# A change to a kernel

A Trainium2 kernel in raw Bass. Each change is traced through the code before it is run; then its result is given, and at the end why.

## The inputs

From the reference program:

~~~python
D_MODEL = 1024
BATCH = 1
SEQ = 128
DEPTH = 2
DEC_BATCH = 1
DEC_SEQ = 128
PAST_LEN = 128
GRID_W = 64
HEAD_DIM = 64
ROPE_THETA = 10000.0
ROPE_FREQS = HEAD_DIM // 4
Q_BLOCK = 128
RMS_EPS = 1e-6
N_EVEN = (DEPTH + 1) // 2
N_ODD = DEPTH // 2
A_Q_HEADS = 8
A_KV_HEADS = 2
A_GROUP = A_Q_HEADS // A_KV_HEADS
B_HEADS = 4
B_V_DIM = 2 * HEAD_DIM
A_Q_W = A_Q_HEADS * HEAD_DIM
A_KV_W = A_KV_HEADS * HEAD_DIM
B_QK_W = B_HEADS * 2 * HEAD_DIM
B_V_W = B_HEADS * B_V_DIM
AB_IN = A_Q_W + 2 * A_KV_W + 2 * B_QK_W + B_V_W
AB_OUT = A_Q_W + B_V_W
AB_SPLITS = (A_Q_W, A_Q_W + A_KV_W, A_Q_W + 2 * A_KV_W, A_Q_W + 2 * A_KV_W + B_QK_W,
             A_Q_W + 2 * A_KV_W + 2 * B_QK_W)
C_HEADS = 16
C_WIDTH = C_HEADS * HEAD_DIM
NA_ROWS = 8
NA_COLS = 16
N_EXPERTS = 16
N_GROUPS = 4
EXPERTS_PER_GROUP = N_EXPERTS // N_GROUPS
TOP_K = 2
D_EXPERT = 1024
kernel_name = 'hybrid_diffusion_prefix_step'
F32 = jnp.float32
~~~

The reference program's inputs, by name, type and shape:

~~~text
x_prompt: float32 [1, 128, 1024]
x_sample: float32 [1, 128, 1024]
cache_a_k: float32 [1, 1, 128, 2, 64]
cache_a_v: float32 [1, 1, 128, 2, 64]
cache_b_k: float32 [1, 1, 128, 4, 2, 64]
cache_b_v: float32 [1, 1, 128, 4, 128]
cache_c_k: float32 [1, 1, 128, 16, 64]
cache_c_v: float32 [1, 1, 128, 16, 64]
c: float32 [1, 1024]
c_ctx: float32 [1024]
w_mod: float32 [2, 1024, 6144]
b_mod: float32 [2, 6144]
norm_mix: float32 [2, 1024]
norm_ffn: float32 [2, 1024]
w_in_ab: float32 [1, 1024, 2304]
w_out_ab: float32 [1, 1024, 1024]
a_q_norm: float32 [1, 64]
a_k_norm: float32 [1, 64]
b_q_norm: float32 [1, 64]
b_k_norm: float32 [1, 64]
lam_q1: float32 [1, 64]
lam_k1: float32 [1, 64]
lam_q2: float32 [1, 64]
lam_k2: float32 [1, 64]
b_subln: float32 [1, 128]
w_in_c: float32 [1, 1024, 3072]
w_out_c: float32 [1, 1024, 1024]
c_q_norm: float32 [1, 64]
c_k_norm: float32 [1, 64]
c_rpb: float32 [1, 16, 15, 31]
w_router: float32 [1024, 16]
b_router: float32 [16]
w_gate: float32 [2, 16, 1024, 1024]
w_up: float32 [2, 16, 1024, 1024]
w_down: float32 [2, 16, 1024, 1024]
~~~

## The kernel

This version passes the check below. Parts that the changes do not touch are left out, as marked.

~~~python
import numpy as np
import concourse.bass as bass
from concourse import mybir
from contextlib import ExitStack
F32 = mybir.dt.float32
I32 = mybir.dt.int32
ALU = mybir.AluOpType
ACT = mybir.ActivationFunctionType
AX = mybir.AxisListType
D = 1024
P = 128
DC = D // P
TT = 2
# ... lines 14 to 25 left out
UC = 512
SLOTS = 6
CAP = 64
ROUNDS_MAX = TT * P // CAP
PAIRS = NE // 2
MOE_UNITS = 12
GC = 4 * UC
AHEAD = 4
OUTSIDE = AHEAD + 7
SHIFT = 3
LAST_PIECES = [(6, 0, 2), (6, 2, 4), (8, 0, 2), (8, 2, 4), (10, 0, 2), (10, 2, 3), (10, 3, 4)]
CONST = {}
_at = 0
for _name, _n in (("ident", P), ("mhalf", HD),
                  ("upper", P), ("ones", P), ("iota", CAP), ("iota1", CAP), ("selg", 8),
                  ("neg", P), ("low4", 16), ("cos", HD), ("ssin", HD), ("thr", ROUNDS_MAX - 1),
                  ("before", ROUNDS_MAX * NE)):
    CONST[_name] = (_at, _n)
    _at += _n
NCONST = _at
NFIRST = CONST["upper"][0]
def constants():
    c = np.zeros((P, NCONST), np.float32)
    def block(name):
        at, n = CONST[name]
        return c[:, at:at + n]
    row, lane = np.arange(P)[:, None], np.arange(P)[None, :]
    block("ident")[:] = row == lane
    block("upper")[:] = row < lane
    block("ones")[:] = 1.0
    block("iota")[:] = np.arange(CAP)[None, :]
    block("iota1")[:] = 1.0 + np.arange(CAP)[None, :]
    for j in range(4):
        for t in range(TT):
            block("selg")[:, 2 * j + t] = (np.arange(P) == 32 * j + t) | (np.arange(P) == 32 * j + 2)
    block("mhalf")[:] = -0.5
    col = np.arange(P) % GRID_W
    first = np.clip(col - NA_COLS // 2, 0, GRID_W - NA_COLS)
    inside = (col[None, :] >= first[:, None]) & (col[None, :] < first[:, None] + NA_COLS)
    block("neg")[:] = np.where(inside, 0.0, MASKED)
    block("low4")[:] = (np.arange(4)[None, :] < np.arange(4)[:, None]).reshape(1, 16)
    freq = 10000.0 ** (-np.arange(16, dtype=np.float32) / np.float32(16))
    for half, pos in enumerate((np.arange(P) // GRID_W, np.arange(P) % GRID_W)):
        angle = pos.astype(np.float32)[:, None] * freq.astype(np.float32)[None, :]
        for part, sign in ((0, -1.0), (1, 1.0)):
            at = half * 32 + part * 16
            block("cos")[:, at:at + 16] = np.cos(angle)
            block("ssin")[:, at:at + 16] = sign * np.sin(angle)
    block("before")[:] = -1.0 - CAP * np.repeat(np.arange(ROUNDS_MAX), NE)[None, :]
    block("thr")[:] = CAP * np.arange(1, ROUNDS_MAX)[None, :]
    return c
NORMED = {0: [(0, 8, 0), (512, 2, 1), (768, 8, 2), (1280, 8, 3)], 1: [(0, 16, 4), (1024, 16, 5)]}
SPANS = {0: [(0, 640), (768, 1792)], 1: [(0, 2048)]}
SQUARED = {0: 1792, 1: 2048}
ROPED = [(0, 10), (768, 16)]
QKV_COLS = {0: AB_IN, 1: 3 * C_W}
IN_UNITS = {l: -(-QKV_COLS[l] // UC) for l in QKV_COLS}
Q_CHUNKS = {0: [0, 768], 1: [0, 512]}
O_COLS = {0: [0, 768], 1: [0, 512]}
K_JOBS = {(0, 0): 2, (0, 1): 3, (1, 0): 2, (1, 1): 4}
BATCHES = 4
TURNS = 2 * BATCHES
ORDER = {0: (2, 3, 0, 1), 1: (0, 1, 2, 3)}
def turn(l, j):
    return (1 if j < BATCHES else 0), ORDER[l][j % BATCHES]
FILL = {
    0: {"front": [("in", 0, 1), ("hT", 0, 0), ("in", 1, 1), ("in", 2, 1), ("in", 3, 1)],
        "head": [("mod", 0, 1, 0), ("in", 4, 1), ("mod", 0, 1, 1), ("in", 0, 0), ("mod", 0, 1, 2), ("in", 1, 0)],
        "keys": [("mod", 0, 1, 3), ("in", 2, 0)],
        "scores": [("mod", 0, 2, 0), ("in", 3, 0), ("mod", 0, 2, 1)],
        0: [("in", 4, 0), ("modT", 1)],
        1: [("T", 0), ("mod", 0, 2, 2), ("mod", 0, 2, 3)],
        2: [("modT", 2), ("mod", 1, 0, 0), ("mod", 1, 0, 1)],
        3: [("mod", 1, 0, 2), ("oT", 1), ("mod", 1, 0, 3)],
        4: [("wo", 0, 1), ("nextT", 0)],
        5: [("wo", 1, 1)],
        (6,): [("mod", 1, 1, 0)],
        6: [("oT", 0)],
        (7,): [("mod", 1, 1, 1)],
        7: [("hT", 1, 1), ("wo", 0, 0), ("rt", 1), ("hk", 1), ("woh", 0), ("woh", 1), ("rc",), ("xT",), ("mod", 1, 1, 2),
            ("rt", 0), ("hT", 1, 0), ("mod", 1, 1, 3), ("hk", 0), ("pos",), ("nextT", 1)]},
# ... lines 107 to 117 stand in the diff
        (7,): [("modT", 2)],
        7: [("hT", 1, 1), ("wo", 0, 0), ("hk", 1), ("woh", 0), ("woh", 1), ("rt", 1), ("xT",),
            ("rt", 0), ("hT", 1, 0), ("hk", 0), ("pos",)]}}
def banks_of(l, item):
    kind, rest = item[0], item[1:]
    if kind == "mod":
        return []
    if kind == "in":
        return [("qkv", l) + rest]
    if kind == "nextT":
        return [("modT", 1) + rest]
    if kind == "T":
        return [("T", l, rest[0], i) for i in range(2 + K_JOBS[l, rest[0]])]
    if kind == "hT":
        return [("hT", l) + rest + (h,) for h in range(2)]
    if kind == "xT":
        return [("xT", l, h) for h in range(2)]
    if kind == "hk":
        return [("hk", l, rest[0], h) for h in range(2)]
    if kind == "rt":
        return [("rt", l, rest[0])]
    if kind == "pos":
        return [("pos", l), ("count", l)]
    return [(kind, l) + rest]
def dense_units(l):
    inputs, out = [("in", l, u) for u in range(IN_UNITS[l])], [("out", l, u) for u in range(2)]
    mods = lambda l, g: [("mod", l, g, k) for k in range(4)]
    if l == 0:
        return mods(0, 0) + inputs + mods(0, 1) + mods(0, 2) + mods(1, 0) + out + mods(1, 1)
    scales = mods(1, 2)
    return inputs + scales[0:2] + out + scales[2:4]
def points(l):
    return ["front", "head", "keys", "scores"] + [p for j in range(TURNS) for p in ((j,), j)]
def released(l):
    order = [("mod", 0, 0, k) for k in range(4)] if l == 0 else []
    for point in points(l):
        for item in FILL[l].get(point, []):
            if item[0] == "mod":
                order.append(item)
            elif item == ("woh", 1):
                order.append(("out", l, 1))
            elif item[0] in ("in", "wo") and item[2] == 0:
                order.append(("in" if item[0] == "in" else "out", l, item[1]))
    return order
EMPTIED_BY = {"vecT": "dve", "bT": "dve", "modT": "dve", "T": "act", "S": "act", "PT": "act",
              "O": "dve", "oT": "act", "wo": "dve", "woh": "dve", "hk": "act", "rc": "dve", "pos": "dve", "count": "dve"}
APART = ("in", 0, 4)
def ring_units(l):
    return [u for u in dense_units(l) if u != APART]
def pt_jobs(l, t, b):
    return 2 if t == 1 and (l == 1 or b < 2) else 1
def squared_cols(l, u):
    return max(0, min(UC, SQUARED[l] - u * UC))
def psum_jobs():
    names = [("vecT",), ("bT",)]
    for l in range(LAYERS):
        def add(*items):
            for item in items:
                names.extend(banks_of(l, item))
        add(("hT", 0, 1))
        if l == 0:
            add(("modT", 0))
        add(*FILL[l]["front"])
        add(*FILL[l]["head"])
        add(("T", 1))
        add(*FILL[l]["keys"])
        for j in range(2):
            add(*[("S",) + turn(l, j) + (e,) for e in range(2)])
        add(*FILL[l]["scores"])
        for j in range(TURNS):
            t, b = turn(l, j)
            add(*[("PT", t, b, k) for k in range(pt_jobs(l, t, b))])
            if j + 2 < TURNS:
                add(*[("S",) + turn(l, j + 2) + (e,) for e in range(2)])
            add(*FILL[l].get((j,), []))
            add(("O", t, b))
            add(*FILL[l].get(j, []))
        names.append(None)
    def engine(name):
        kind = name[0]
# ... lines 198 to 203 left out
        if kind == "qkv":
# ... lines 205 to 208 left out
def build(nc, a):
    ctx = ExitStack()
    with ctx:
# ... lines 212 to 269 left out
        qkv = [work[:, 3072 * t:3072 * (t + 1)] for t in range(TT)]
# ... lines 271 to 376 left out
        scored, heads = [("S", 0) + turn(0, 3) + (e,) for e in range(2)], [("T", 0, 0, i) for i in range(2 + K_JOBS[0, 0])]
# ... lines 378 to 387 left out
        mods_used = {u: i + 1 for i, u in enumerate(u for l in range(LAYERS) for u in released(l) if u[0] == "mod")}
# ... lines 389 to 402 left out
        projected = [("qkv", l, u, t) for l in range(LAYERS)
                     for name, _ in jobs if name[0:2] == ("qkv", l) for u, t in [name[2:]] if squared_cols(l, u)]
# ... lines 405 to 422 left out
        def read_at(unit):
            if unit[0] == "mod":
# ... lines 425 to 427 left out
            return filled, fill(("qkv", l, u, 0) if kind == "in" else ("woh", l, 1) if u else ("wo", l, 0, 0))
        def emptied_by(name):
            return emptied[engine_of[name]], done_at[name]
# ... lines 431 to 450 left out
        def _(sp):
            def load(g):
                u, slot = units[g], dense_slot(g)
                if u[0] == "mod":
# ... lines 455 to 459 left out
            def experts(l):
# ... lines 461 to 547 left out
                sp.wait_ge(*emptied_by(("wo", l, 1, 1)))
# ... lines 549 to 556 left out
                for k in range(free, SLOTS):
                    load_first(k)
                    if free_order[l][k - SLOTS] == ("out", l, 0):
# ... lines 560 to 564 left out
                        sp.wait_ge(*emptied_by(("woh", l, 1)))
# ... lines 566 to 579 left out
                for n in (1, 2):
                    for k in range(2 * l if n == 1 else 0, MOE_UNITS):
                        if (n, k) == (1, SLOTS):
                            load_where_kept()
                        elif ring_turn(n, k) is None:
# ... lines 585 to 633 left out
        def _(pool):
# ... lines 635 to 644 left out
            pool.wait_ge(filled, fill(("qkv", 0, 1, 1)))
# ... lines 646 to 664 left out
            def spread_gates(l):
# ... lines 666 to 668 left out
                if l == 1:
                    pool.wait_ge(x_ready, 8)
                    pool.wait_ge(filled, fill(("S", 1) + turn(1, BATCHES - 1) + (1,)))
# ... lines 672 to 675 left out
            for l in range(LAYERS):
                if l == 1:
                    power("norm", 1, 0, 1)
                    power("norm", 1, 0, 0)
                    pool.wait_ge(filled, fill(("qkv", 1, 0, 1)))
# ... lines 681 to 684 left out
                    pool.wait_ge(filled, fill(("qkv", 1, 1, 1)))
# ... lines 686 to 695 left out
                pool.wait_ge(*emptied_by(("qkv", l, IN_UNITS[l] - 1, 0)))
# ... lines 697 to 700 left out
                for name, at, n in outs:
                    pool.dma_start(a[name], qkv[0][:, at:at + n]).then_inc(out_kv[l], 16)
# ... lines 703 to 712 left out
        def _(pe):
            order = iter(range(len(jobs)))
            def bank_free(name):
                k = number[name]
                assert k == next(order), name
                if k >= 7 and k not in after_loop:
                    pe.wait_ge(*emptied_by(jobs[k - 7][0]))
# ... lines 720 to 730 left out
            def mod(l, group, k):
                halves = (l, group, k) == (0, 0, 3)
                w = rows2[3 if halves else arrived(("mod", l, group, k))]
# ... lines 734 to 770 left out
            def project(l, u, t):
                if ("in", l, u) == APART:
                    pe.wait_ge(gbuf_unit_loaded, 16)
                    w = in_gbuf
                else:
                    w = ring[arrived(("in", l, u))]
                n = unit_cols(("in", l, u))
                b = bank_free(("qkv", l, u, t))
                first = (u, t) == (0, 1)
                for h in range(2):
                    if not first:
                        pe.wait_ge(*emptied_by(("hT", l, 0, t, h)))
                for i in range(DC):
                    c = 4 * ((i + 1) % 2) + i // 2
                    if first and i < 6:
                        pe.wait_ge(chunk_ready[("dve", "act")[i % 2]], 3 * l + i // 2 + 1)
                    elif first:
                        pe.wait_ge(*emptied_by(("hT", l, 0, t, (i + 1) % 2)))
                    ins = pe.matmul(b[:, 0:n], hT[:, c, t * P:(t + 1) * P], w[:, c, 0:n], start=i == 0, stop=i == DC - 1)
                ins.then_inc(filled, 1)
            def out_project(l, u, t):
                w = ring[arrived(("out", l, u))]
                b = bank_free(("wo", l, u, t))
                pe.wait_ge(*emptied_by(("O", l, t, ORDER[l][-1])))
                if l == 0:
                    pe.wait_ge(*emptied_by(("oT", 0, t)))
                for c in range(DC):
                    ins = pe.matmul(b[:, :], oT(l, t, c), w[:, c, :], start=c == 0, stop=c == DC - 1)
                ins.then_inc(filled, 1)
            def last_out(l, half):
                w, n = ring[arrived(("out", l, 1))], UC // 2
                b = bank_free(("woh", l, half))
                for c in range(DC):
                    ins = pe.matmul(b[:, 0:n], oT(l, 0, c), w[:, c, half * n:(half + 1) * n], start=c == 0, stop=c == DC - 1)
                ins.then_inc(filled, 1)
            def outputs_transposed(l, t):
                pe.wait_ge(o_ready, 2 - t)
                transposes(("oT", l, t), [qkv[t][:, 768 + i * P:768 + (i + 1) * P] for i in range(4)])
            def heads_transposed(l, t):
                pe.wait_ge(normed, 2 * l + 2 - t)
                if t == 1:
                    pe.wait_ge(ld_cache[l], 16 * (4 if l == 0 else 2))
                X = qkv[t]
                chunk = lambda base, at: base[:, at:at + P]
                parts = [[chunk(X, at + i * P) for i in range(4)] for at in Q_CHUNKS[l]]
                if l == 0:
                    parts += [([chunk(cache, 0)] if t else []) + [chunk(X, 512)], [chunk(X, 1280 + i * P) for i in range(4)]]
                    if t:
                        parts += [[chunk(cache, 256 + i * P) for i in range(4)]]
                else:
                    parts += [[chunk(X, 1024 + (4 * h + i) * P) for i in range(4)] for h in range(2)]
                    if t:
                        parts += [[chunk(cache, (4 * h + i) * P) for i in range(4)] for h in range(2)]
                for i, p in enumerate(parts):
                    transposes(("T", l, t, i), p)
            def scores(l, j):
                t, b = turn(l, j)
                if j % BATCHES == 0:
                    for i in range(2 + K_JOBS[l, t]):
                        pe.wait_ge(*emptied_by(("T", l, t, i)))
                nk = P * (1 + t)
                banks = [bank_free(("S", l, t, b, e)) for e in range(2)]
                for i in range(2):
                    for e in range(2):
                        h = 4 * b + 2 * i + e
                        kc = h // 2 if l == 1 else (h // 4 if h < 8 else 2 + (h - 8) // 2)
                        rows = slice(64 * e, 64 * e + 64)
                        ins = pe.matmul(banks[e][:, i * nk:(i + 1) * nk], QT[rows, h // 2, :], KT[rows, kc, 0:nk],
                                        start=True, stop=True, tile_position=(64 * e, 0))
                        if i == 1:
                            ins.then_inc(filled, 1)
            def probs_transposed(l, j):
                t, b = turn(l, j)
                pe.wait_ge(shared, l * TURNS + j + 1)
                heads = range(2) if l == 0 and b >= 2 else range(4)
                chunks = [(kc, h) for kc in range(1 + t) for h in heads]
                per = len(chunks) // pt_jobs(l, t, b)
                for k in range(pt_jobs(l, t, b)):
                    transposes(("PT", l, t, b, k), [PR[:, j % 2, h, kc * P:(kc + 1) * P] for kc, h in chunks[k * per:(k + 1) * per]])
            def values(l, j):
                t, b = turn(l, j)
                X, pt = qkv[t], PTs[:, j % 2]
# ... lines 853 to 860 stand in the diff
                    for h in range(2):
                        at = P * (2 * (b - 2) + h)
                        for kc in range(1 + t):
                            ins = pe.matmul(ob[:, h * P:(h + 1) * P], pt[:, 2 * kc + h, :], keys(kc, 1792 + at, 768 + at, P),
                                            start=kc == 0, stop=kc == t)
                elif l == 0:
                    for kc in range(1 + t):
                        for e in range(2):
                            ins = pe.matmul(ob[64 * e:64 * e + 64, 0:2 * P], keys(kc, 640 + HD * b, 128 + HD * b, HD),
                                            pt[:, 4 * kc + 2 * e:4 * kc + 2 * e + 2, :], start=kc == 0, stop=kc == t,
                                            tile_position=(0, 64 * e))
                else:
                    for i in range(2):
                        for kc in range(1 + t):
                            for e in range(2):
                                at = HD * (4 * b + 2 * i + e)
                                ins = pe.matmul(ob[64 * e:64 * e + 64, i * P:(i + 1) * P], keys(kc, 2 * C_W + at, C_W + at, HD),
                                                pt[:, 4 * kc + 2 * e + i, :], start=kc == 0, stop=kc == t,
                                                tile_position=(0, 64 * e))
                ins.then_inc(filled, 1)
            def logits(l, t):
                if t == 0:
                    pe.wait_ge(router_scaled, l + 1)
                pe.wait_ge(ld_router, 32)
                b = bank_free(("rt", l, t))
                for c in range(DC):
                    if c % 4 == 0:
                        pe.wait_ge(*emptied_by(("hT", l, 1, 1, c // 4) if t else ("xT", l, c // 4)))
                    ins = pe.matmul(b[:, 0:NE], hT[:, c, t * P:(t + 1) * P], (wr if t else wr0)[:, c, :], start=c == 0, stop=c == DC - 1)
                ins.then_inc(filled, 1)
                if (l, t) == (1, 0):
                    keep_busy(2)
            def token_rows(l, t):
                for h in range(2):
                    if (l, t, h) == (1, 0, 1):
                        keep_busy(4)
                    pe.wait_ge(*emptied_by(("hT", l, 1, t, h)))
                    transposes(("hk", l, t, h), [hT[:, 4 * h + i, t * P:(t + 1) * P] for i in range(4)])
            def shift_logits(l):
                pe.wait_ge(*emptied_by(("modT", l, 1)))
                pe.wait_ge(ld_router, 32)
                b = bank_free(("rc", 0)) if l == 0 else sums_bank
                for c in range(DC):
                    ins = pe.matmul(b[:, 0:NE], modc[:, l, 2, 0, c:c + 1].to_broadcast([P, P]), wr[:, c, :], start=c == 0, stop=c == DC - 1)
                ins.then_inc(filled if l == 0 else shift_ready, 1)
            def rows_transposed(l):
                pe.wait_ge(x_ready, 8 * l + 4)
                for h in range(2):
                    transposes(("xT", l, h), [channels(x[:, 0, :], 4 * h + i) for i in range(4)])
                if l == 1:
                    pe.wait_ge(mod_emptied, 6)
                    keep_busy(2)
            def positions(l):
                pe.wait_ge(ld_const, 16)
                pe.wait_ge(mask_ready, l + 1)
                b = bank_free(("pos", l))
                pe.matmul(b[:, 0:16], K("upper"), chosen[:, 0, :], start=True, stop=True)
                pe.matmul(b[:, 16:32], K("upper"), chosen[:, 1, :], start=True, stop=False)
                pe.matmul(b[:, 16:32], K("ones"), chosen[:, 0, :], start=False, stop=True).then_inc(filled, 1)
                b = bank_free(("count", l))
                pe.matmul(b[:, 0:16], K("ones"), chosen[:, 0, :], start=True, stop=False)
                pe.matmul(b[:, 0:16], K("ones"), chosen[:, 1, :], start=False, stop=True).then_inc(filled, 1)
            def meanwhile(l, point):
                job = {"in": project, "modT": mod_transposed, "wo": out_project, "rt": logits, "hk": token_rows,
                       "oT": outputs_transposed, "hT": norm, "T": heads_transposed, "pos": positions, "woh": last_out}
                for item in FILL[l].get(point, []):
                    if item[0] == "mod":
                        mod(*item[1:])
                    elif item[0] == "nextT":
                        mod_transposed(1, item[1])
                    elif item[0] in ("rc", "xT"):
                        {"rc": shift_logits, "xT": rows_transposed}[item[0]](l)
                    else:
                        job[item[0]](l, *item[1:])
            def attention(l):
                meanwhile(l, "head")
                heads_transposed(l, 1)
                meanwhile(l, "keys")
                scores(l, 0)
                scores(l, 1)
                meanwhile(l, "scores")
                for j in range(TURNS):
                    probs_transposed(l, j)
                    if j + 2 < TURNS:
                        scores(l, j + 2)
# ... lines 946 to 948 left out
            def experts(l):
# ... lines 950 to 971 left out
                def product(n, k, banks, lhs, ready, half_done=None):
# ... lines 973 to 977 left out
                    for e in range(2):
                        if apart[e]:
                            pe.wait_ge(m["kept_loaded1" if n else f"kept_loaded{e}"], 16 * (KEPT_LOADS[1, l] + KEPT_AGAIN if n else KEPT_LOADS[e, l]))
                        elif slots[e] is None:
# ... lines 982 to 1055 left out
                pe.wait_ge(*emptied_by(before[0]))
                for t in range(TT):
                    for h in range(2):
                        pe.wait_ge(*emptied_by(("hk", l, t, h)))
# ... lines 1060 to 1065 left out
                def pair(n, final=False):
# ... lines 1067 to 1073 left out
                    if isinstance(n, int) and n == 0:
                        for name in behind:
                            pe.wait_ge(*emptied_by(name))
                        gather(0, (1,))
                    elif not final:
# ... lines 1079 to 1123 left out
            for k in range(4):
                mod(0, 0, k)
# ... lines 1126 to 1134 left out
        def _(act):
# ... lines 1136 to 1141 left out
            def mod(l, group):
# ... lines 1143 to 1188 left out
            def project(l, u, t):
                name, n, m = ("qkv", l, u, t), unit_cols(("in", l, u)), squared_cols(l, u)
                b = bank_of(name)
                act.wait_ge(filled, fill(name))
                ins = act.activation(qkv[t][:, u * UC:u * UC + n], b[:, 0:n], ACT.Copy)
# ... lines 1194 to 1199 left out
            def heads_transposed(l, t):
                own = P * t
                for i in range(2 + K_JOBS[l, t]):
                    name = ("T", l, t, i)
# ... lines 1204 to 1207 left out
                    elif l == 1:
                        at = 0 if i >= 4 else own
                        dst = KT[:, 4 * (i % 2):4 * (i % 2) + 4, at:at + P]
                    elif i == 2:
# ... lines 1212 to 1247 left out
            def meanwhile(l, point):
                for item in FILL[l].get(point, []):
                    if item[0] == "in" and engine_of[("qkv", l) + item[1:]] == "act" or item[0] == "in" and squared_cols(l, item[1]):
                        project(l, *item[1:])
                    elif item[0] == "mod" and item[3] == 3:
                        mod(*item[1:3])
                    elif item[0] in ("oT", "hT") or item[0] == "T" and l == 1:
                        {"oT": outputs_transposed, "hT": modulate, "T": heads_transposed}[item[0]](l, *item[1:])
            def attention(l):
# ... lines 1257 to 1261 left out
                meanwhile(l, "scores")
# ... lines 1263 to 1323 left out
            act.wait_ge(*emptied_by(("vecT",)))
            act.activation(sig[:, :], vT[:, 0:16], ACT.Sigmoid).then_inc(sig_ready, 1)
            for l in range(LAYERS):
                norm(l, 0, 1)
                if l == 0:
                    mod(0, 0)
# ... lines 1330 to 1346 left out
                if l == 0:
                    mod(1, 1)
# ... lines 1349 to 1351 left out
        def _(dve):
# ... lines 1353 to 1362 left out
            def mod(l, group):
# ... lines 1364 to 1383 left out
                if group != 1:
                    dve.wait_ge(*emptied_by(name))
# ... lines 1386 to 1424 left out
            def largest_logit(l, t):
                name = ("rt", l, t)
                dve.wait_ge(filled, fill(name))
                if t == 0:
                    dve.wait_ge(*(emptied_by(("rc", 0)) if l == 0 else (shift_taken, 1)))
                    dve.scalar_tensor_tensor(out=lg[:, :], in0=bank_of(name)[:, 0:NE], scalar=ss[:, 0:1], in1=rc[:, :],
                                             op0=ALU.mult, op1=ALU.add).then_inc(emptied["dve"], 1)
                    dve.wait_ge(*emptied_by(name))
                then(dve.tensor_reduce(st2[:, t:t + 1], bank_of(name)[:, 0:NE] if t else lg[:, :], AX.X, ALU.max))
                dve.tensor_scalar(st2[:, t:t + 1], st2[:, t:t + 1], -1.0, None, ALU.mult).then_inc(logit_max, 1)
            def project(l, u, t):
                name, n, m = ("qkv", l, u, t), unit_cols(("in", l, u)), squared_cols(l, u)
# ... lines 1437 to 1441 left out
                elif t == 1:
                    dve.wait_ge(filled, fill(name))
                    dve.tensor_copy(qkv[1][:, u * UC:u * UC + n], bank_of(name)[:, 0:n]).then_inc(emptied["dve"], 1)
            def heads_of(t, lo, n):
                return qkv[t][:, lo:lo + n * HD].rearrange("p (h d) -> p h d", d=HD)
            def qk_asked(l, t):
                dve.wait_ge(*emptied_by(("qkv", l, 3, t)))
# ... lines 1449 to 1463 left out
            def rotate():
                dve.wait_ge(ld_const, 16)
                ssin = K("ssin").rearrange("p (a b f) -> p a b f", a=2, b=2)
                for lo, n in ROPED:
                    v, w = (z[:, lo:lo + n * HD].rearrange("p (h a b f) -> p h a b f", a=2, b=2, f=16) for z in (qkv[1], rot))
# ... lines 1469 to 1476 left out
                for lo, n in ROPED:
                    cols = slice(lo, lo + n * HD)
                    ins = dve.tensor_tensor(qkv[1][:, cols], qkv[1][:, cols], rot[:, cols], ALU.add)
# ... lines 1480 to 1485 left out
            def maxima(l, j):
                t, b = turn(l, j)
                nk = P * (1 + t)
                if j >= 2:
                    dve.wait_ge(*emptied_by(("S", l) + turn(l, j - 2) + (1,)))
# ... lines 1491 to 1506 left out
            def shares(l, j):
                t, b = turn(l, j)
                nk, s, r = P * (1 + t), j % 2, rinv[:, j % 2, :]
                dve.wait_ge(*emptied_by(("S", l, t, b, 1)))
# ... lines 1511 to 1523 left out
            def outputs(l, j):
# ... lines 1525 to 1528 left out
                dst = qkv[t][:, at:at + 256] if l == 0 and b >= 2 else oT(l, t, 2 * b, 2)
                dve.tensor_copy(dst, bank_of(name)[:, 0:256]).then_inc(emptied["dve"], 1)
            def sub_asked(t):
                v = qkv[t][:, 768:1280].rearrange("p (h d) -> p h d", h=4)
                w = qkv[t][:, 0:512].rearrange("p (h d) -> p h d", h=4)
                dve.wait_ge(*emptied_by(("O", 0, t, 3)))
# ... lines 1535 to 1537 left out
            def sub_norm(t):
                v = qkv[t][:, 768:1280].rearrange("p (h d) -> p h d", h=4)
# ... lines 1540 to 1542 left out
            def out_project(l, u, t):
# ... lines 1544 to 1547 left out
                dve.wait_ge(*emptied_by(name))
                dve.tensor_tensor(x[:, t, cols], x[:, t, cols], tmp[:, k % 2, :], ALU.add).then_inc(x_ready, 1)
            def last_out(l):
                n = UC // 2
                for half in range(2):
# ... lines 1553 to 1555 left out
                    dve.wait_ge(*emptied_by(name))
                    ins = dve.tensor_tensor(x[:, 0, cols], x[:, 0, cols], tmp[:, 1, half * n:(half + 1) * n], ALU.add)
                ins.then_inc(x_ready, 1)
            def meanwhile(l, point):
                for item in FILL[l].get(point, []):
                    if item[0] in ("in", "modT", "wo", "hT"):
                        {"in": project, "modT": mod, "wo": out_project, "hT": modulate}[item[0]](l, *item[1:])
                    elif item[0] == "nextT":
                        mod(1, item[1])
            def attention(l):
# ... lines 1566 to 1572 left out
                meanwhile(l, "scores")
# ... lines 1574 to 1604 left out
            def router(l):
                flat = lambda v: v[:, :, :].rearrange("p t e -> p (t e)")
                per_token = lambda v: v.unsqueeze(2).to_broadcast([P, TT, NE])
                for t in (1, 0):
                    dve.wait_ge(*(emptied_by(("rt", l, 1)) if t else (prompt_scored, l + 1)))
# ... lines 1610 to 1636 left out
                dve.wait_ge(*emptied_by(name))
            def slots(l):
# ... lines 1639 to 1643 left out
                dve.wait_ge(*emptied_by(name))
                for t in range(TT):
                    ins = dve.tensor_tensor(table(slot_t, t), by_rounds(slot_of[:, t, :]), K("before").rearrange("p (r e) -> p r e", e=NE), ALU.add)
# ... lines 1647 to 1652 left out
            def experts(l):
# ... lines 1654 to 1674 left out
                def hidden(n, h):
# ... lines 1676 to 1679 left out
                    elif isinstance(n, int) and n == 0:
# ... lines 1681 to 1731 left out
                if l == 0:
                    mod(1, 1)
# ... lines 1734 to 1769 left out
            for l in range(LAYERS):
                if l == 0:
                    norm_asked(0, 0, 1)
                    normed_rows(0, 0, 1)
                    mod(0, 0)
# ... lines 1775 to 1829 left out
~~~

## The check

Each version is built for the chip and then run in the instruction-level simulator with its race detector on. The run must end, and the outputs must be finite and agree with the reference within bounds. A version can fail by a data race, a semaphore race, a deadlock, NaN or inf, wrong values, a read of memory that it has not written, or a refusal by the build. The simulator fills memory that was never written with NaN and refuses most reads of bytes that still belong to an earlier tile.

## Change 1, to the kernel above

~~~diff
--- before.py
+++ after.py
@@ -107,11 +107,11 @@
     1: {"front": [("in", 0, 1), ("hT", 0, 0), ("in", 1, 1), ("in", 2, 1), ("in", 3, 1)],
         "head": [("in", 0, 0), ("in", 1, 0)],
         "keys": [("in", 2, 0), ("in", 3, 0)],
-        "scores": [("in", 4, 1), ("in", 5, 1)],
-        0: [("in", 4, 0)],
-        1: [("T", 0), ("mod", 1, 2, 0), ("in", 5, 0)],
-        2: [("mod", 1, 2, 1)],
-        3: [("mod", 1, 2, 2)],
+        "scores": [("in", 4, 1), ("in", 4, 0)],
+        0: [("mod", 1, 2, 0), ("in", 5, 1)],
+        1: [("T", 0), ("mod", 1, 2, 1), ("in", 5, 0)],
+        2: [("mod", 1, 2, 2)],
+        3: [],
         4: [("wo", 0, 1)],
         5: [("wo", 1, 1)],
         (6,): [("mod", 1, 2, 3)],
@@ -853,8 +853,10 @@
                 ob = bank_free(("O", l, t, b))
                 for k in range(pt_jobs(l, t, b)):
                     pe.wait_ge(*emptied_by(("PT", l, t, b, k)))
-                if j % BATCHES == 0:
-                    pe.wait_ge(*emptied_by(("qkv", l, IN_UNITS[l] - 1, t)))
+                if l == 0 and j % BATCHES == 0:
+                    pe.wait_ge(*emptied_by(("qkv", 0, 4, t)))
+                elif l == 1 and b % 2 == 0:
+                    pe.wait_ge(*emptied_by(("qkv", 1, 4 + b // 2, t)))
                 def keys(kc, own, kept, width):
                     return cache[:, kept:kept + width] if kc < t else X[:, own:own + width]
                 if l == 0 and b >= 2:
~~~

### Trace

1. Hunks in order.
- `FILL[1]`: ("in",5,1) leaves "scores" for point 0. ("in",4,0) leaves point 0 for "scores". mod(1,2,0), mod(1,2,1) and mod(1,2,2) each come one point earlier, and point 3 becomes empty. This touches the PSUM job order, the weight slots, the `emptied` counts and `qkv[t][:,2048:3072]`.
- `values`: the single wait on the last unit becomes ("qkv",0,4,t) for layer 0 at j%4==0, and ("qkv",1,4+b//2,t) for layer 1 at even b.

2. Does layer 0 keep its wait? AB_IN = 512 + 256 + 1024 + 512 = 2304, and ceil(2304/512) = 5, so `IN_UNITS[0] - 1` is 4. The name is the same.

3. Does each layer 1 turn wait for the V columns it reads? The operand is `X[:, own:own + width]` with own = `2 * C_W + at` and at = 64*(4b+2i+e).
- b=0 reads 2048..2303 and b=1 reads 2304..2559. Both lie in unit 4 (2048..2559).
- b=2 reads 2560..2815 and b=3 reads 2816..3071. Both lie in unit 5.
- `ORDER[1]` is (0,1,2,3), so j=0 waits for (1,4,1), j=2 for (1,5,1), j=4 for (1,4,0) and j=6 for (1,5,0).
- The odd b values follow on the same PE queue, behind a wait already passed for the same unit.
The cache part (kc<t) is not produced by these units. Every own column is covered.

4. Are those units projected before the wait that needs them? ("in",5,1) runs at point 0, after values(1,0). The first wait on it in `values` is in values(1,2), two turns later. ("in",5,0) stays at point 1 and is needed at j=6. ("in",4,0) moves to "scores" and is needed at j=4. No wait comes before its own producer in PE order.

5. PSUM ring, numbered from the first S job of layer 1.
- S(0) = 0,1; S(1) = 2,3; qkv(4,1) = 4; qkv(4,0) = 5.
- PT(0) = 6,7; S(2) = 8,9; O(0) = 10; qkv(5,1) = 11.
- PT(1) = 12,13; S(3) = 14,15; O(1) = 16; T(0) = 17..20; qkv(5,0) = 21.
Before the change, job 5 was (5,1) and job 11 was (4,0), so only these two swap and all other numbers stand. PE calls `bank_free` in this same order: "scores" fill, then PT, S, O and the fill of j. The `k == next(order)` assertion therefore holds. Nothing is double booked.

6. Could the swap close a cycle? Job 11 waits for job 4, the DVE or ACT copy of (4,1), which needs only its `filled` count and the work ahead of it on that engine. Job 12 waits for job 5, (4,0), whose drain needs only its fill and the work ahead of it on that engine. Job 18 waits for job 11, (5,1). By then PE has issued O(1) and S(3), so DVE work on turns 0, 1 and the maxima of 3 has its inputs. The loop bodies of ACT and DVE in `attention` are left out, but no printed wait ties the drain of 11 to job 18 or later.

7. Which engine drains the moved units, and does its order match the counts? `squared_cols(1, 4)` is max(0, 2048-2048) = 0, and unit 5 gives 0 too. The DVE `project` copies in `elif t == 1`, which points to DVE for t=1 and ACT for t=0. ACT thus gains a job in layer 1 "scores". The table lists S(0), S(1) before it, and the relevant ACT lines are left out. Layer 0 puts ("in",3,0) at the same point, with 256 squared columns, so `meanwhile` makes ACT run `project` there as well. The ACT routine is generic in l, but the exact count of the new job cannot be confirmed from the printed lines.

8. Pool sends `qkv[0]` out after `emptied_by(("qkv", l, IN_UNITS[l] - 1, 0))`, which is (5,0). (4,0) is now drained earlier than before and still ahead of (5,0). If both are ACT jobs, strict FIFO plus the later count covers both.

9. Weight slots. The old release order is in0..in3, in4, m0, in5, m1, m2, m3, out0, out1; the new one is in0..in3, in4, m0, m1, in5, m2, m3, out0, out1. The loads are in0..in5, m0, m1, out0, out1, m2, m3.
- m0 takes the slot of in0, m1 of in1, out0 of in2, out1 of in3, m2 of in4, m3 of m0.
- PE uses m0 at point 0 (in0 released in "head"), m1 at point 1, m2 at point 2 (in4 released in "scores"), and m3 at (6,) (m0 released at point 0).
No load waits for a release behind its own use. Use out of load order was already present, since the old m2 ran before out0. `released` reads the new FILL, so the expert loads see m1 and in5 exchanged, each through its own `read_at`. The reuse follows the table.

10. The mod counter. `mods_used` counts mods in release order, still m0, m1, m2, m3. In ACT's `meanwhile`, `mod` triggers only on `item[3] == 3`, which did not move. mod has no job in the seven-bank ring (`banks_of` returns []). The previous group (1,1) was handled in layer 0's experts, so starting group 2 one turn earlier meets no group still open. PE's mod wait itself is left out.

11. Does late ("in",5,1) read a source something now overwrites? It reads `hT[:, c, P:2P]`. Between "scores" and point 0, DVE's `outputs(1, 0)` writes `oT(1, 1, 0, 2)`. If oT for layer 1 shared bytes with the t=1 half of hT, that write would race with job 11. The definition of oT is left out, so this stays open. The printed modulation order, hT(1,1) before wo(0,0), fits either placement. No printed line shows an alias.

12. Is the destination, `qkv[1][:, 2560:3072]`, used by anybody between the old and new place? The layer 1 transposes read columns 0..2047, the norms stop at 2048, and values for b=0,1 stop at 2559. First use is values(1,2), behind its wait.

13. Weighing. Column ranges, producers, ring numbers and slot releases all agree. The riskiest new access is values(1,2) reading `qkv[1][:, 2560:2816]`, and it is closed by `pe.wait_ge(*emptied_by(("qkv", 1, 4 + b // 2, t)))` with b=2. What remains is the unseen placement of oT, which would give a data race, and the unseen drain order in ACT. Neither is shown to fail, so the forecast is a pass.

Verdict before the run: it passes the check (chance of passing: 71 in 100).

### Result

The version passed the check. It also gave the right result on a Trainium2 chip.

## Why change 1 passed

A near version deadlocked:

~~~text
DeadlockException: Deadlock detected!
simulate(): machine quiescent with 49 timeline(s) still parked — deadlock:
  core 0 I-1116: parked on SemWait { wait: SyncWait { sync_type: semaphore, id: 185, ant_name: Some("qk_normed"), wait_mode: sem_ge_imm, wait_value: Some(4), wait_reg: None }, receive_overhead_ns: 8 }
  core 0 I-2969: parked on SemWait { wait: SyncWait { sync_type: semaphore, id: 102, ant_name: Some("bank_emptied_dve"), wait_mode: sem_ge_imm, wait_value: Some(50), wait_reg: None }, receive_overhead_ns: 29 }
[cut]
~~~

From that version to this one:

~~~diff
--- before.py
+++ after.py
@@ -854,6 +854,8 @@
                 for k in range(pt_jobs(l, t, b)):
                     pe.wait_ge(*emptied_by(("PT", l, t, b, k)))
-                if j % BATCHES == 0:
-                    pe.wait_ge(*emptied_by(("qkv", l, IN_UNITS[l] - 1, t)))
+                if l == 0 and j % BATCHES == 0:
+                    pe.wait_ge(*emptied_by(("qkv", 0, 4, t)))
+                elif l == 1 and b % 2 == 0:
+                    pe.wait_ge(*emptied_by(("qkv", 1, 4 + b // 2, t)))
                 def keys(kc, own, kept, width):
                     return cache[:, kept:kept + width] if kc < t else X[:, own:own + width]
~~~

The easiest break is a PE wait on a job that PE itself issues later. `FILL[1]` now puts `("in", 5, 1)` at point 0. The job order in `psum_jobs` places `("O", t, b)` before those fills, so the projection follows `values(1, 0)`.

`pe.wait_ge(*emptied_by(("qkv", 1, 4 + b // 2, t)))` keeps this sound. At b=0 it asks for unit 4, projected at "scores". At b=2, two turns later, it asks for unit 5. Turns b=0,1 read V columns 2048..2559 and b=2,3 read 2560..3071, so no value is read before its drain.

The near version kept `if j % BATCHES == 0:` with `IN_UNITS[l] - 1`, which is 5 in layer 1. At j=0 PE then waited for the drain of `("qkv", 1, 5, 1)`, whose matmuls stand behind that wait on its own queue. The parked wait on `bank_emptied_dve` for 50 is likely this one, since DVE copies t=1 units; the message names neither engine nor job. The `qk_normed` wait for 4 is likely a consequence.

The rule, from the code: an in-order engine must not wait for the drain of a fill that it issues later. The old order projected unit 5 of t=1 at "scores", ahead of the same wait.

The trace in hindsight. Steps 3 and 4 decided it: each turn's V columns lie in the unit waited for, and "No wait comes before its own producer in PE order".

Step 9 has "m3 of m0". In its own load list m3 is twelfth, so with six slots it takes the slot of the sixth unit released, m0. That slot is released at point 0, still before m3 at (6,), so the conclusion stands. The slot mapping itself is assumed, as `dense_slot` is left out.

Steps 6, 7, 10 and 11 rest partly on left-out lines. The pass settles, for the simulator, the doubts about the ACT drain count and the placement of `oT`; the correct chip run agrees but proves no absence of a race.

To carry over. When projections move later in an in-order PE program, list for every remaining PE wait which job it names and check that PE issues that job first; then check that any narrowed wait still covers the columns each turn reads.
